# A change to a kernel

A Trainium2 kernel in Tile. Each change is traced through the code before it is run; then its result is given, and at the end why.

## The inputs

From the reference program:

~~~python
D_MODEL = 1024
BATCH = 1
SEQ = 256
DEPTH = 2
HEAD_DIM = 64
BLOCK = 128
WINDOW = 128
A_Q_HEADS = 8
A_KV_HEADS = 2
A_GROUP = A_Q_HEADS // A_KV_HEADS
B_HEADS = 4
B_V_DIM = 2 * HEAD_DIM
D_FF = 2816
RMS_EPS = 1e-6
NEG_INF = -1e30
A_Q_COLS = A_Q_HEADS * HEAD_DIM
A_KV_COLS = A_KV_HEADS * HEAD_DIM
B_QK_COLS = B_HEADS * 2 * HEAD_DIM
B_V_COLS = B_HEADS * B_V_DIM
IN_COLS = A_Q_COLS + 2 * A_KV_COLS + 2 * B_QK_COLS + B_V_COLS
MIX_WIDTH = A_Q_COLS + B_V_COLS
SPLITS = list(np.cumsum([A_Q_COLS, A_KV_COLS, A_KV_COLS, B_QK_COLS, B_QK_COLS]))
kernel_name = "hybrid_swa_sink_diffattn_alibi_macaron"
_drawn_inputs = setup_inputs
def setup_inputs(seed: int = 0) -> dict:
    key = jax.random.key(seed)
    ks = jax.random.split(key, 24)
    f32 = jnp.float32
    def nrm(k, shape, scale):
        return jax.random.normal(k, shape, f32) * scale
    def gain(k, shape):
        return 1.0 + 0.02 * jax.random.normal(k, shape, f32)
    return {
        "x": jax.random.normal(ks[0], (BATCH, SEQ, D_MODEL), f32),
        "ffn1_norm": gain(ks[1], (DEPTH, D_MODEL)),
        "ffn1_w_gate": nrm(ks[2], (DEPTH, D_MODEL, D_FF), D_MODEL ** -0.5),
        "ffn1_w_up": nrm(ks[3], (DEPTH, D_MODEL, D_FF), D_MODEL ** -0.5),
        "ffn1_w_down": nrm(ks[4], (DEPTH, D_FF, D_MODEL), D_FF ** -0.5),
        "mix_norm": gain(ks[5], (DEPTH, D_MODEL)),
        "w_in": nrm(ks[6], (DEPTH, D_MODEL, IN_COLS), D_MODEL ** -0.5),
        "sink": nrm(ks[7], (DEPTH, A_Q_HEADS), 0.5),
        "lam_q1": nrm(ks[8], (DEPTH, HEAD_DIM), 0.1),
        "lam_k1": nrm(ks[9], (DEPTH, HEAD_DIM), 0.1),
        "lam_q2": nrm(ks[10], (DEPTH, HEAD_DIM), 0.1),
        "lam_k2": nrm(ks[11], (DEPTH, HEAD_DIM), 0.1),
        "diff_subln": gain(ks[12], (DEPTH, B_V_DIM)),
        "w_out": nrm(ks[13], (DEPTH, MIX_WIDTH, D_MODEL), MIX_WIDTH ** -0.5),
        "ffn2_norm": gain(ks[14], (DEPTH, D_MODEL)),
        "ffn2_w_gate": nrm(ks[15], (DEPTH, D_MODEL, D_FF), D_MODEL ** -0.5),
        "ffn2_w_up": nrm(ks[16], (DEPTH, D_MODEL, D_FF), D_MODEL ** -0.5),
        "ffn2_w_down": nrm(ks[17], (DEPTH, D_FF, D_MODEL), D_FF ** -0.5),
        "final_norm": gain(ks[18], (D_MODEL,)),
    }
def setup_inputs(seed=0):
    import zlib
    import numpy as np
    out = dict(_drawn_inputs(seed))
    spreads = {}
    factors = {'ffn1_norm': 4.012,
     'sink': 47.0,
     'lam_q1': 2.725,
     'diff_subln': 18.475,
     'ffn2_norm': 5.64,
     'final_norm': 8.422,
     'lam_k2': 4.095}
    for name, (base, spread) in spreads.items():
        noise = np.random.default_rng([zlib.crc32(name.encode()), seed]).standard_normal(out[name].shape)
        drawn = base * np.exp(spread * noise) if base else spread * noise
        out[name] = __import__('jax').numpy.asarray(drawn.astype(out[name].dtype))
    for name, factor in factors.items():
        out[name] = (out[name] * factor).astype(out[name].dtype)
    return out
~~~

## The kernel

This version passes the check below. Parts that the changes do not touch are left out, as marked.

~~~python
import math
from contextlib import ExitStack
import concourse.bass as bass
import concourse.tile as tile
from concourse import mybir
from concourse.masks import make_identity
from concourse._compat import with_exitstack
F32 = mybir.dt.float32
F32R = mybir.dt.float32r
AF = mybir.ActivationFunctionType
ALU = mybir.AluOpType
P = 128
D = 1024
S = 256
DEPTH = 2
FF = 2816
KC = D // P
FC = FF // P
NGRP = FF // 512
HB = 4
EPS = 1e-6
QA, KA, VA, QB, KB, VB = 0, 512, 640, 768, 1280, 1792
BIG = 1e33
# ... lines 24 to 35 stand in the diff
    tp = ctx.enter_context(tc.tile_pool(name="tp", bufs=1))
    ps = ctx.enter_context(tc.tile_pool(name="ps", bufs=1, space=bass.MemoryType.PSUM))
    uid = [0]
    def nm_(s):
        uid[0] += 1
        return f"{s}_{uid[0]}"
    def bank():
        return ps.tile([P, 512], F32, tag="ps", bufs=8, name=nm_("ps"))
    def halves(b):
        return b.rearrange("p (a n) -> p a n", a=2)
    def blk(dt=F32R):
        return s4.tile([P, 2, 512], dt, tag="s4", name=nm_("s4"))
# ... lines 48 to 57 stand in the diff
        def __init__(self, kn, n, moves, key=None, prep=None, src=None, free=None, behind=None):
            self.kn, self.n, self.moves, self.prep = kn, n, moves, prep
            self.behind = behind
            self.key = object() if key is None else key
            self.src = self.key if src is None else src
            self.free = [self.src] if free is None else free
    specs = []
    raws = {}
# ... lines 66 to 68 left out
    def rows(w, c0, n, k0=0, kn=None):
        kn = (w.shape[0] // P if kn is None else kn)
        return w[k0 * P:(k0 + kn) * P, c0:c0 + n].rearrange("(k p) n -> p k n", p=P)
    def plain(w, c0, n, k0=0, kn=None, **how):
# ... lines 73 to 75 left out
    def seven(wg, wu, c0, downs):
# ... lines 77 to 80 left out
        def gather(k, to):
            def add():
                pool.dma_start(raws[to], w[k], accum_op=ALU.add)
            return add
        def plus(x, to):
            def prep():
                for h in (0, 2):
                    x_, t_ = [raws[i][:, h:h + 2] for i in (x, to)]
                    dve.tensor_tensor(t_, t_, x_, op=ALU.add)
            return prep
        def both(*fs):
            def prep():
                for f_ in fs:
                    f_()
# ... lines 95 to 105 left out
    def emit_dma(i):
        s = specs[i]
        raws[s.key] = raw = wp.tile([P, s.kn, s.n], F32, tag="raw", bufs=N_RAW, name=nm_("raw"))
        for dst, src in s.moves(raw):
            if i > 1:
                sp.dma_start(dst, src)
            else:
                for k in range(s.kn):
                    sp.dma_start(dst[:, k:k + 1], src[:, k:k + 1])
                    yield
        if s.behind is not None:
            s.behind()
    def emit_split(i):
        s = specs[i]
        kn, n, raw = s.kn, s.n, raws[s.src]
        hi = wp.tile([P, kn, n], F32R, tag="whi", bufs=N_HI, name=nm_("whi"))
        lo = wp.tile([P, kn, n], F32R, tag="wlo", bufs=N_LO, name=nm_("wlo"))
        loaded[i] = (hi, lo)
        cuts = [0, kn // 2, kn] if i > 1 and (i not in fine or kn < 4) else [kn * j // 4 for j in range(5)]
        for a, b in zip(cuts, cuts[1:]):
            if n == D:
                views = [(t[0][:, a:b, c:c + 512], t[1][:, a:b, c:c + 512], t[2][:, a:b, c:c + 512])
                         for t in [(raw, hi, lo)] for c in (0, 512)]
            elif i not in paired:
                views = [(raw[:, a:b], hi[:, a:b], lo[:, a:b])]
            else:
                views = [(raw.rearrange("p k (s c d) -> p c k s d", s=2, c=2)[:, c, a:b],
                          hi.rearrange("p k (c s d) -> p c k s d", s=2, c=2)[:, c, a:b],
                          lo.rearrange("p k (c s d) -> p c k s d", s=2, c=2)[:, c, a:b]) for c in range(2)]
            for r_, h_, l_ in views:
                act.copy(h_, r_)
                dve.tensor_tensor(l_, r_, f(h_), op=ALU.subtract)
            if i < 2:
                yield
        for k in s.free:
            raws.pop(k)
    def emit_early(i):
# ... lines 143 to 169 stand in the diff
            down = lambda g, h: plain(wd[l], h * 512, 512, 4 * g, 4)
            for k0 in (0, 4):
                specs.extend(plain(w[l], 0, 512, k0, 4) for w in (wg, wu))
            for g in range(1, NGRP):
                downs = [down(g - 1, h) for h in range(2)]
                if g in SEVEN:
                    specs.extend(seven(wg[l], wu[l], g * 512, downs))
                else:
                    specs.extend(plain(w[l], g * 512, 512, k0, 4) for w in (wg, wu) for k0 in (0, 4))
                    specs.extend(downs)
            for k0 in (0, 4):
                def gu_moves(t, k0=k0, ws=(wg[l], wu[l])):
                    return [(t[:, :, h * 256:h * 256 + 256], rows(w, FF - 256, 256, k0, 4)) for h, w in enumerate(ws)]
                specs.append(Step(4, 512, gu_moves))
# ... lines 184 to 189 left out
        for c0 in (KB, KB + 256, QB, QB + 256):
            specs.append(plain(wi, c0, 256))
        specs.append(plain(wi, KA, 256))
        for c in range(2):
            def qa_moves(t, c=c, wi=wi):
                return [(t[:, :, h * P:(h + 1) * P], rows(wi, QA + h * 256 + c * P, P)) for h in range(2)]
            paired.add(len(specs))
            specs.append(Step(KC, 256, qa_moves))
        for k0 in (0, 4):
            specs.append(plain(wi, VB, 512, k0, 4))
        wo = w_out[l]
        for k0 in (4, 6):
            specs.append(plain(wo, 0, D, k0, 2))
        for k0 in (0, 2):
            def o_moves(t, k0=k0, wo=wo):
                return [(t[g * 64:g * 64 + 64], wo[g * 256 + k0 * 64:g * 256 + (k0 + 2) * 64].rearrange("(k p) n -> p k n", p=64))
                        for g in range(2)]
            specs.append(Step(2, D, o_moves))
        fine.update(range(mixed + 2, len(specs)))
# ... lines 209 to 215 stand in the diff
        def squares(self, t, c, n):
# ... lines 217 to 244 stand in the diff
            def make(x, y, op):
                v = tmp().rearrange("p a (c s) -> p (a c) s", c=2)
                dve.tensor_tensor(v, x, y, op=op)
                sm = blk().rearrange("p a (c s) -> p (a c) s", c=2)
                act.copy(sm[:, :, 0:P], v)
                dve.tensor_tensor(sm[:, :, P:S], v, f(sm[:, :, 0:P]), op=ALU.subtract)
                self.sm.append(sm)
                return v
            s1 = make(b1, t1, ALU.subtract)
            s2 = make(s1, t0, ALU.add)
            make(t1, t0, ALU.subtract)
            make(b0, s2, ALU.subtract)
        def quarter(self, t, b):
            def of(k):
                xv = self.xs[2 * b + k // 2][:, k % 2]
                return xv[:, t * P:(t + 1) * P], xv[:, S + t * P:S + (t + 1) * P]
            return of
        def summed(self, i):
            return lambda k: (self.sm[i][:, k, 0:P], self.sm[i][:, k, P:S])
        def stats(self, n=512):
            ms = tmp("ms", 2, (P, 2))
            dve.tensor_reduce(ms, self.ss.rearrange("p t (h q) -> p t h q", q=n // 256)[:, :, :, 0],
                              axis=mybir.AxisListType.X, op=ALU.add)
            dve.tensor_scalar(ms, ms, 1.0 / D, EPS, op0=ALU.mult, op1=ALU.add)
            self.r = tmp("r", 2, (P, 2))
            pool.tensor_tensor(self.r, ms, mhalf[:, 0:2], op=ALU.pow)
            self.hr = tmp("hr", 2, (P, 2))
            dve.tensor_scalar_mul(self.hr, self.r, 0.5)
        def spread(self, sl):
# ... lines 274 to 287 stand in the diff
        for e in early:
            next(e)
    ones = const.tile([P, P], F32, name="ones")
    pool.memset(ones, 1.0)
    mhalf = const.tile([P, 8], F32, name="mhalf")
    pool.memset(mhalf, -0.5)
    gcol = const.tile([P, NG], F32, name="gcol")
    gsl = bank()
    pe.transpose(gsl[:, 0:16], grow1, ident[:16, :16])
# ... lines 297 to 312 stand in the diff
    qscA = const.tile([P, 4], F32, name="qscA")
    qscB = const.tile([P, 4], F32, name="qscB")
# ... lines 315 to 362 stand in the diff
        act.activation(lex, lsum, AF.Exp)
        dve.tensor_tensor(nlam, lex[:, 1], lex[:, 0], op=ALU.subtract)
        for l in range(DEPTH):
            dve.tensor_scalar_add(nlam[:, l:l + 1], nlam[:, l:l + 1], -lam_init[l])
            dve.tensor_scalar_mul(gsub[:, l:l + 1], gcol[:, 48 + l:49 + l], 1.0 - lam_init[l])
    def tokens(accs, xs, w, k0, ks=range(4), first=0, last=KC - 1, order=None):
        hi, lo = w
        for k, t in (order or [(k, t) for k in ks for t in range(2)]):
# ... lines 371 to 379 stand in the diff
    def bc(r, n=2):
        return r.unsqueeze(1).to_broadcast([P, n, S])
    KALL = [(k, k) for k in range(KC)]
    def narrow(acc, w, j, xs, kcs, first, last):
        hi, lo = w
        for i, (wk, xk) in enumerate(kcs):
# ... lines 386 to 399 stand in the diff
        norm.spread(bank())
        return sls
    def ngroup(norm, w):
        sl = halves(bank())
        for j in range(2):
            narrow(sl[:, j], w, j, norm.xs, KALL, True, True)
        return sl
# ... lines 407 to 460 stand in the diff
            u2 = put(flat(), p6, m1, ALU.subtract)
            u3 = put(flat(), p7, u2, ALU.add)
# ... lines 463 to 471 stand in the diff
            up(h, u3, g1, 1)
            p3 = prod(norm.summed(3))
            put(u2, u2, p3, ALU.add)
# ... lines 475 to 495 stand in the diff
        def down(hT, g, h, w):
            tokens(accs[h], [None] * (2 * g) + hT, w, 4 * g, last=(FC - 1, G4 - 1) if final and h else FC - 1)
        gs, us = [bank(), bank()], [bank(), bank()]
# ... lines 499 to 536 stand in the diff
    def ffn_end(parts, last):
        accs, hT, rest = parts
        hT = [None] * (2 * (NGRP - 1)) + hT
        hE = []
        w = {0: weights()}
        def group(h, order, a=None, c=slice(None), first=0):
            tokens(a or accs[h], hT, [t[:, :, c] for t in w[h]], G4, first=first, last=last[h], order=order)
        def tail(h, order=BY_TOKENS, a=None, c=slice(None)):
            tokens(a or accs[h], [None] * (2 * NGRP) + hE, [t[:, h, :, c] for t in w["rest"]], 4 * NGRP, last=last[h], order=order)
        group(0, [(k, t) for k in range(3) for t in range(2)])
# ... lines 547 to 553 stand in the diff
        res = Residual(nxt, parts[0])
        group(1, [(0, t) for t in range(2)])
        tail(0)
# ... lines 557 to 564 stand in the diff
        nxt.late = res.late
    def mix(l, norm, nxt_norm):
        kbs = {}
        den_b = tmp("den_b", 1, (P, HB, 4))
        den_a = tmp("den_a", 1, (P, 4, 4))
        def k_finish(t, n, names):
            kt = blk()
            split(kt[:, :n], t[:, :n])
            for i in range(n):
                kbs[names[i]] = kt[:, i]
        def rmul(sl):
            t = tmp()
            dve.tensor_tensor(t, sl, bc(norm.R), op=ALU.mult)
# ... lines 578 to 586 left out
        def scores(q, kb, dist, slopes, init, den):
            sl = [bank(), bank()]
# ... lines 589 to 607 left out
        def soft_b(h, q):
            den = den_b[:, h]
            e, _ = scores(q, kbs["b", h], distB, [slopeB[h]] * 2, [3e38] * 4, den)
            d2 = den.rearrange("p (t a) -> p a t", a=2)
            r = tmp("rc", 4, (P, 2))
            dve.reciprocal(r, d2[:, 1])
            dve.scalar_tensor_tensor(r, in0=r, scalar=nlam[:, l:l + 1], in1=d2[:, 0], op0=ALU.mult, op1=ALU.mult)
            for t in range(2):
                dve.scalar_tensor_tensor(e[:, t, 0:256], in0=e[:, t, 256:512], scalar=r[:, t:t + 1],
                                         in1=e[:, t, 0:256], op0=ALU.mult, op1=ALU.add)
            return e
        def soft_a(c, q):
            ns = nsnk[:, l, c].rearrange("p t s -> p (t s)")
            den = den_a[:, c]
            e, negm = scores(q, kbs["a"], distA, [slopeA[c], slopeA[c + 4]], [ns[:, n:n + 1] for n in range(4)], den)
            es = tmp("es", 4, (P, 4))
            dve.tensor_tensor(es, negm, snk[:, l, c].rearrange("p t s -> p (t s)"), op=ALU.add)
# ... lines 625 to 631 stand in the diff
        q1 = q_finish(ngroup(norm, weights()), [qscB[:, 2:3], qscB[:, 3:4]])
        a_b = [soft_b(0, q0[0]), soft_b(1, q0[1])]
        tkv = rmul(ngroup(norm, weights()))
        k_finish(tkv, 1, ["a"])
        a_b += [soft_b(2, q1[0]), soft_b(3, q1[1])]
        qA0 = q_finish(ngroup(norm, weights()), [qscA[:, 0:1], qscA[:, 1:2]])
        vsl = halves(bank())
        vA = tmp("vA", 1, (P, 2, P))
        for kc in range(2):
            pe.transpose(vsl[:, kc, 0:P], tkv[:, 1, kc * P:(kc + 1) * P], ident)
        act.copy(vA, vsl[:, :, 0:P])
        qA1 = q_finish(ngroup(norm, weights()), [qscA[:, 2:3], qscA[:, 3:4]])
        p_a = [soft_a(0, qA0[0]), soft_a(1, qA0[1])]
        def keys_first(pick):
            out_ = blk(F32)
            for kc in range(2):
                tsl = bank()
# ... lines 649 to 659 left out
        for k0 in (0, 4):
            hi, lo = weights()
            for k in range(4):
                kk = k0 + k
                xv = norm.xs[kk // 2][:, kk % 2]
                for t in range(2):
                    xh, xl = xv[:, t * P:(t + 1) * P], xv[:, S + t * P:S + (t + 1) * P]
# ... lines 667 to 669 left out
            if k0 == 0:
                p_a += [soft_a(2, qA1[0]), soft_a(3, qA1[1])]
                aT.append(keys_first_b(1))
                pT = [keys_first_a(0)]
        act.activation(vB[:, 0], vsl[0], AF.Copy, scale=norm.r[:, 0:1])
        dve.tensor_scalar_mul(vB[:, 1], vsl[1], norm.r[:, 1:2])
        for c in range(1, 4):
            pT.append(keys_first_a(c))
        oT = [blk() for _ in range(4)]
        osl = [bank() for _ in range(2)]
        for t in range(2):
            for h in range(HB):
                for kc in range(2):
                    c0 = (h % 2) * 256 + t * P
                    pe.matmul(osl[t][:, h * P:(h + 1) * P], lhsT=aT[h // 2][:, kc, c0:c0 + P],
                              rhs=vB[:, kc, h * P:(h + 1) * P], start=kc == 0, stop=kc == 1)
        def turned(o):
# ... lines 687 to 693 stand in the diff
            ss = tmp("ss", 1, (P, 2, HB))
            for t in range(2):
                sq = tmp().rearrange("p a n -> p (a n)")
                act.activation(sq, osl[t], AF.Square)
                dve.tensor_reduce(ss[:, t], sq.rearrange("p (h d) -> p h d", h=HB), axis=mybir.AxisListType.X, op=ALU.add)
            d1 = den_b.rearrange("p h (t a) -> p a t h", a=2)[:, 0]
            dd = tmp("dd", 1, (P, 2, HB))
            dve.scalar_tensor_tensor(dd, in0=d1, scalar=EPS, in1=d1, op0=ALU.mult, op1=ALU.mult)
            dve.scalar_tensor_tensor(ss, in0=ss, scalar=1.0 / P, in1=dd, op0=ALU.mult, op1=ALU.add)
            rb = tmp("rb", 1, (P, 2, HB))
            pool.tensor_tensor(rb.rearrange("p t h -> p (t h)"), ss.rearrange("p t h -> p (t h)"), mhalf, op=ALU.pow)
            on = blk(F32)
            for t in range(2):
                dve.tensor_tensor(on[:, t].rearrange("p (h d) -> p h d", h=HB), osl[t].rearrange("p (h d) -> p h d", h=HB),
                                  rb[:, t].unsqueeze(2).to_broadcast([P, HB, P]), op=ALU.mult)
            for hp, src in enumerate(turned(on)):
                dst = oT[2 + hp]
                act.activation(dst[:, :, 0:S], src, AF.Copy, scale=gsub[:, l:l + 1])
                dve.scalar_tensor_tensor(dst[:, :, S:512], in0=src, scalar=gsub[:, l:l + 1], in1=f(dst[:, :, 0:S]),
                                         op0=ALU.mult, op1=ALU.subtract)
        oa = [bank() for _ in range(2)]
        for t in range(2):
            for c in range(4):
                if (t, c) == (1, 2):
                    norm_b()
# ... lines 719 to 725 stand in the diff
        oan = blk(F32)
        for t in range(2):
            dve.tensor_tensor(oan[:, t].rearrange("p (c a d) -> p c a d", c=4, a=2),
                              oa[t].rearrange("p (c a d) -> p c a d", c=4, a=2),
                              ra[:, :, 2 * t:2 * t + 2].unsqueeze(3).to_broadcast([P, 4, 2, 64]), op=ALU.mult)
        accs = [[bank(), bank()] for _ in range(2)]
# ... lines 732 to 753 stand in the diff
    fss = const.tile([P, 2, 4], F32, name="fss")
    gf = []
    def final_gain():
        gf.append(blk(F32))
        sp.dma_start(gf[0].rearrange("p a n -> p (a n)"), nf.partition_broadcast(P))
        pool.memset(fss, 0.0)
    for l in range(DEPTH):
        final = l == DEPTH - 1
# ... lines 762 to 769 stand in the diff
        if not final:
            norm = Norm((l + 1) * 8)
            ffn_close(parts, norm)
    def close(t, c0, n, acc):
        xv = xk[:, t, c0:c0 + n]
        dve.tensor_tensor(xv, acc, xv, op=ALU.add)
        jk = tmp().rearrange("p a n -> p (a n)")
        act.activation(jk[:, :n], xv, AF.Square, accum_out=fss[:, t, c0 // 256:c0 // 256 + 1])
        if c0 == 0:
            pool.tensor_tensor(xv, xv, gf[0][:, 0], op=ALU.mult)
    def finish(t):
        rf = tmp("rf", 2, (P, 1))
        dve.tensor_reduce(rf, fss[:, t], axis=mybir.AxisListType.X, op=ALU.add)
        dve.tensor_scalar(rf, rf, 1.0 / D, EPS, op0=ALU.mult, op1=ALU.add)
# ... lines 784 to 789 left out
    accs = parts[0]
    group, tail = ffn_end(parts, ((FC - 1), FC - 1))
    dve.tensor_tensor(xk[:, 1, 512:D], xk[:, 1, 512:D], accs[1][1], op=ALU.add)
    group(1, [(k, 0) for k in range(2)])
# ... lines 794 to 796 left out
    group(1, [(k, 0) for k in (2, 3)])
# ... lines 798 to 800 left out
    for c in (0, 256):
        acc = bank()[:, 0:256]
        cols = slice(c, c + 256)
        group(1, [(k, 1) for k in range(4)], [None, acc], cols, G4)
# ... lines 805 to 811 left out
def kernel(**inputs):
# ... lines 813 to 819 left out
    for name in _INS:
        a = _np.ascontiguousarray(inputs[name])
        arrays[f"in_{name}_dram"] = a
        args.append(nc.dram_tensor(f"in_{name}_dram", a.shape, _mybir.dt.from_np(a.dtype), kind="ExternalInput").ap())
    for i, (shape, dtype) in enumerate(_OUTS):
        dt = _mybir.dt.from_np(_np.dtype(dtype))
        args.append(nc.dram_tensor(f"out_{i}_dram", shape, dt, kind="ExternalOutput").ap())
# ... lines 827 to 831 left out
~~~

## The check

Each version is built for the chip and then run in the instruction-level simulator with its race detector on. The run must end, and the outputs must be finite and agree with the reference within bounds. A version can fail by a data race, a semaphore race, a deadlock, NaN or inf, wrong values, a read of memory that it has not written, or a refusal by the build. The simulator fills memory that was never written with NaN and refuses most reads of bytes that still belong to an earlier tile. Tile gives a tile its slot at its first write; tiles of one tag take their slots in the order in which the code first writes them, while other ready work may be reordered; a deadlock over slots is found when the kernel is built.

## Change 1, to the kernel above

~~~diff
--- before.py
+++ after.py
@@ -24,12 +24,25 @@
 LOOK, AHEAD = 2, 8
 N_RAW, N_HI, N_LO = 6, 3, 3
 N_S4 = 16
-SEVEN = (1, 3, 4)
+SEVEN = ()
 @with_exitstack
 def trunk(ctx: ExitStack, tc: tile.TileContext, x, n1, g1, u1, d1, nm, w_in, sink,
           lq1, lk1, lq2, lk2, subln, w_out, n2, g2, u2, d2, nf, out):
     nc = tc.nc
-    pe, act, dve, pool, sp = nc.tensor, nc.scalar, nc.vector, nc.gpsimd, nc.sync
+    pool, sp = nc.gpsimd, nc.sync
+    class Kept:
+        def __init__(self, eng):
+            self.eng = eng
+        def __getattr__(self, name):
+            issue = getattr(self.eng, name)
+            def call(*a, **k):
+                ins = issue(*a, **k)
+                if kept[0]:
+                    tc.keep_in_program_order(ins)
+                return ins
+            return call
+    kept = [True]
+    pe, act, dve = Kept(nc.tensor), Kept(nc.scalar), Kept(nc.vector)
     const = ctx.enter_context(tc.tile_pool(name="const", bufs=1))
     wp = ctx.enter_context(tc.tile_pool(name="wp", bufs=1))
     s4 = ctx.enter_context(tc.tile_pool(name="s4", bufs=N_S4))
@@ -48,10 +61,6 @@
     def tmp(tag="tmp", bufs=5, shape=(P, 2, 256), dt=F32):
         return tp.tile(list(shape), dt, tag=tag, bufs=bufs, name=nm_(tag))
     f = lambda t: t.bitcast(F32)
-    def mm(*a, **k):
-        tc.keep_in_program_order(pe.matmul(*a, **k))
-    def flip(*a):
-        tc.keep_in_program_order(pe.transpose(*a))
     def urgent():
         return tc.high_priority(300)
     class Step:
@@ -143,27 +152,30 @@
         yield from emit_dma(i)
         yield from emit_split(i)
     at = dict(use=0, dma=2, prep=2, split=2)
-    def weights():
+    def ahead(n):
+        n = min(n, len(specs) - 1)
+        while True:
+            if at["split"] <= n and at["prep"] > at["split"]:
+                for _ in emit_split(at["split"]):
+                    pass
+                at["split"] += 1
+            elif at["prep"] <= min(n + 1, len(specs) - 1) and at["dma"] > at["prep"] and \
+                    (specs[at["prep"]].prep is None or at["split"] >= at["prep"]):
+                if specs[at["prep"]].prep is not None:
+                    specs[at["prep"]].prep()
+                at["prep"] += 1
+            elif at["dma"] < min(at["use"] + AHEAD, len(specs)) and (specs[at["dma"]].moves is None or len(raws) < N_RAW):
+                if specs[at["dma"]].moves is not None:
+                    for _ in emit_dma(at["dma"]):
+                        pass
+                at["dma"] += 1
+            else:
+                break
+    def weights(look=LOOK):
         i = at["use"]
         at["use"] += 1
         if i > 1:
-            while True:
-                if at["split"] <= min(i + LOOK, len(specs) - 1) and at["prep"] > at["split"]:
-                    for _ in emit_split(at["split"]):
-                        pass
-                    at["split"] += 1
-                elif at["prep"] <= min(i + LOOK + 1, len(specs) - 1) and at["dma"] > at["prep"] and \
-                        (specs[at["prep"]].prep is None or at["split"] >= at["prep"]):
-                    if specs[at["prep"]].prep is not None:
-                        specs[at["prep"]].prep()
-                    at["prep"] += 1
-                elif at["dma"] < min(i + AHEAD, len(specs)) and (specs[at["dma"]].moves is None or len(raws) < N_RAW):
-                    if specs[at["dma"]].moves is not None:
-                        for _ in emit_dma(at["dma"]):
-                            pass
-                    at["dma"] += 1
-                else:
-                    break
+            ahead(i + look)
         return loaded.pop(i)
     for l in range(DEPTH):
         def ffn_specs(wg, wu, wd):
@@ -209,7 +221,7 @@
         ffn_specs(g2, u2, d2)
     xk = const.tile([P, 2, D], F32, name="xk")
     class Norm:
-        def __init__(self, g0, sums=True):
+        def __init__(self, g0, sums=len(SEVEN) > 0):
             self.g0, self.xs, self.sums = g0, [], sums
             self.xg = []
             self.ss = tmp("nss", 2, (P, 2, 4))
@@ -217,28 +229,27 @@
             j_ = tmp("junk", 1, (P, 512))
             act.activation(j_[:, :n], xk[:, t, c:c + n], AF.Square, accum_out=self.ss[:, t, c // 256:c // 256 + 1])
         def pair(self, j):
+            self.operands(j, self.turn(j))
+        def turn(self, j):
             sl = halves(bank())
             for i in range(2):
                 for t in range(2):
-                    flip(sl[:, i, t * P:(t + 1) * P], xk[:, t, (2 * j + i) * P:(2 * j + i + 1) * P], ident)
-            with urgent():
-                self.operands(j, sl)
+                    pe.transpose(sl[:, i, t * P:(t + 1) * P], xk[:, t, (2 * j + i) * P:(2 * j + i + 1) * P], ident)
+            return sl
+        def operands(self, j, sl):
+            xs = blk()
+            self.xs.append(xs)
+            for i in range(2):
+                g = gcol[:, self.g0 + 2 * j + i:self.g0 + 2 * j + i + 1]
+                act.activation(xs[:, i, 0:S], sl[:, i], AF.Identity, scale=g)
+                dve.scalar_tensor_tensor(xs[:, i, S:512], in0=sl[:, i], scalar=g, in1=f(xs[:, i, 0:S]),
+                                         op0=ALU.mult, op1=ALU.subtract)
             if self.sums:
                 if j % 2 == 0:
                     self.xg.append(blk(F32).rearrange("p a (c s) -> p (a c) s", c=2))
                 for i in range(2):
                     act.activation(self.xg[j // 2][:, j % 2 * 2 + i], sl[:, i], AF.Identity,
                                    scale=gcol[:, self.g0 + 2 * j + i:self.g0 + 2 * j + i + 1])
-                if j == 3:
-                    self.make_sums()
-        def operands(self, j, sl):
-            xs = blk()
-            self.xs.append(xs)
-            for i in range(2):
-                g = gcol[:, self.g0 + 2 * j + i:self.g0 + 2 * j + i + 1]
-                self.last_act = act.activation(xs[:, i, 0:S], sl[:, i], AF.Identity, scale=g)
-                self.last = dve.scalar_tensor_tensor(xs[:, i, S:512], in0=sl[:, i], scalar=g, in1=f(xs[:, i, 0:S]),
-                                                     op0=ALU.mult, op1=ALU.subtract)
         def make_sums(self):
             (t0, t1), (b0, b1) = [(t[:, :, 0:P], t[:, :, P:S]) for t in self.xg]
             self.sm = []
@@ -274,14 +285,14 @@
             dg = tmp("dg", 1, (P, S))
             for t in range(2):
                 dve.tensor_scalar_mul(dg[:, t * P:(t + 1) * P], ident, self.r[:, t:t + 1])
-            mm(sl[:, 0:S], lhsT=ones, rhs=dg, start=True, stop=True)
+            pe.matmul(sl[:, 0:S], lhsT=ones, rhs=dg, start=True, stop=True)
             self.R = tmp("R", 1, (P, S))
             act.copy(self.R, sl[:, 0:S])
     NG = 6 * KC + 2
     grow1 = const.tile([16, P], F32, name="grow1")
     ident = const.tile([P, P], F32, name="ident")
     make_identity(nc, ident)
-    pool.dma_start(grow1, n1.rearrange("l (k p) -> (l k) p", p=P))
+    sp.dma_start(grow1, n1.rearrange("l (k p) -> (l k) p", p=P))
     early = [emit_early(0), emit_early(1)]
     for j in range(4):
         act.dma_start(xk[:, :, j * 256:(j + 1) * 256], x[0].rearrange("(t p) d -> p t d", p=P)[:, :, j * 256:(j + 1) * 256])
@@ -297,16 +308,27 @@
     dve.tensor_copy(gcol[:, 0:16], gsl[:, 0:16])
     norm = Norm(0)
     def take_x(k):
-        if k < 4:
-            norm.pair(k)
-            for e in early * 2 if k < 2 else ():
+        g, u = early
+        if k == 0:
+            for j in (0, 1):
+                sl = norm.turn(j)
+                next(g)
+                norm.operands(j, sl)
+                next(u)
+        elif k == 1:
+            for e in (g, u, g, u):
                 next(e)
-        else:
-            with tc.issue_after(norm.last_act.ins):
-                for t in range(2):
-                    for h in range(2):
-                        norm.squares(t, h * 512, 512)
+            norm.pair(2)
+            ahead(2)
+            norm.pair(3)
+        elif k == 2:
+            ahead(3)
+            for t in range(2):
+                for h in range(2):
+                    norm.squares(t, h * 512, 512)
             norm.stats()
+            if norm.sums:
+                norm.make_sums()
     grow = const.tile([NG - 16, P], F32, name="grow")
     distB = const.tile([P, 2, S], F32, name="distB")
     distA = const.tile([P, 2, S], F32, name="distA")
@@ -315,48 +337,45 @@
     snk = const.tile([P, DEPTH, 4, 2, 2], F32, name="snk")
     snk_in = const.tile([P, DEPTH * 8], F32, name="snk_in")
     nsnk = const.tile([P, DEPTH, 4, 2, 2], F32, name="nsnk")
-    lams = []
     lsum = const.tile([P, 2, DEPTH], F32, name="lsum")
     nlam = const.tile([P, DEPTH], F32, name="nlam")
     gsub = const.tile([P, DEPTH], F32, name="gsub")
     slopeA = [2.0 ** -(h + 1) for h in range(8)]
     slopeB = [2.0 ** -(2 * (h + 1)) for h in range(4)]
     lam_init = [0.8 - 0.6 * math.exp(-0.3 * l) for l in range(DEPTH)]
+    dist_i = s4.tile([P, 2, S], mybir.dt.int32, tag="s4", name="dist_i")
+    lams = blk(F32)
+    lin = lams[:, 0].rearrange("p (i d) -> p i d", i=4)
+    lpr = lams[:, 1, 0:2 * DEPTH * 64].rearrange("p (i d) -> p i d", i=2)
+    for i, g in enumerate((nm, n2)):
+        pool.dma_start(grow[i * 16:(i + 1) * 16], g.rearrange("l (k p) -> (l k) p", p=P))
+    pool.dma_start(grow[32:34], subln)
+    pool.dma_start(snk_in, sink.rearrange("l h -> (l h)").partition_broadcast(P))
+    for i, a in enumerate((lq1, lk1, lq2, lk2)):
+        pool.dma_start(lin[:, i], a.rearrange("l d -> (l d)").partition_broadcast(P))
+    pool.iota(dist_i.rearrange("p a b -> p (a b)"), pattern=[[P, 2], [-1, S]], base=0, channel_multiplier=1)
+    for c in range(4):
+        pool.memset(qscA[0:64, c:c + 1], -0.125 / slopeA[c])
+        pool.memset(qscA[64:128, c:c + 1], -0.125 / slopeA[c + 4])
+        pool.memset(qscB[:, c:c + 1], -0.125 / slopeB[c])
+    sv = snk_in.rearrange("p (l s c) -> p l c s", l=DEPTH, s=2)
+    for t in range(2):
+        for l in range(DEPTH):
+            pool.tensor_copy(snk[:, l, :, t, :], sv[:, l])
+    pool.tensor_scalar(nsnk.rearrange("p a b c d -> p (a b c d)"), snk.rearrange("p a b c d -> p (a b c d)"),
+                       -1.0, 0.0, op0=ALU.mult, op1=ALU.add)
+    for i in range(2):
+        pool.tensor_tensor(lpr[:, i], lin[:, 2 * i], lin[:, 2 * i + 1], op=ALU.mult)
     def attention_constants():
-        for i, g in enumerate((nm, n2)):
-            pool.dma_start(grow[i * 16:(i + 1) * 16], g.rearrange("l (k p) -> (l k) p", p=P))
-        pool.dma_start(grow[32:34], subln)
         gsl = bank()
         pe.transpose(gsl[:, 0:NG - 16], grow, ident[:NG - 16, :NG - 16])
         dve.tensor_copy(gcol[:, 16:NG], gsl[:, 0:NG - 16])
-        dist_i = tmp("junk", 1, (P, 512), mybir.dt.int32)
-        pool.iota(dist_i, pattern=[[P, 2], [-1, S]], base=0, channel_multiplier=1)
         dflat = distB.rearrange("p a b -> p (a b)")
         aflat = distA.rearrange("p a b -> p (a b)")
-        dve.tensor_copy(aflat, dist_i)
+        dve.tensor_copy(aflat, dist_i.rearrange("p a b -> p (a b)"))
         dve.scalar_tensor_tensor(dflat, in0=aflat, scalar=-1.0, in1=aflat, op0=ALU.mult, op1=ALU.max)
         dve.tensor_scalar(aflat, dflat, 128.5, BIG, op0=ALU.is_gt, op1=ALU.mult)
         dve.tensor_tensor(aflat, aflat, dflat, op=ALU.add)
-        for c in range(4):
-            pool.memset(qscA[0:64, c:c + 1], -0.125 / slopeA[c])
-            pool.memset(qscA[64:128, c:c + 1], -0.125 / slopeA[c + 4])
-            pool.memset(qscB[:, c:c + 1], -0.125 / slopeB[c])
-        pool.dma_start(snk_in, sink.rearrange("l h -> (l h)").partition_broadcast(P))
-        sv = snk_in.rearrange("p (l s c) -> p l c s", l=DEPTH, s=2)
-        for t in range(2):
-            for l in range(DEPTH):
-                pool.tensor_copy(snk[:, l, :, t, :], sv[:, l])
-        pool.tensor_scalar(nsnk.rearrange("p a b c d -> p (a b c d)"), snk.rearrange("p a b c d -> p (a b c d)"),
-                           -1.0, 0.0, op0=ALU.mult, op1=ALU.add)
-        lams.append(blk(F32))
-        lin = lams[0][:, 0].rearrange("p (i d) -> p i d", i=4)
-        for i, a in enumerate((lq1, lk1, lq2, lk2)):
-            pool.dma_start(lin[:, i], a.rearrange("l d -> (l d)").partition_broadcast(P))
-    def make_lam():
-        lin = lams[0][:, 0].rearrange("p (i d) -> p i d", i=4)
-        lpr = lams[0][:, 1, 0:2 * DEPTH * 64].rearrange("p (i d) -> p i d", i=2)
-        for i in range(2):
-            pool.tensor_tensor(lpr[:, i], lin[:, 2 * i], lin[:, 2 * i + 1], op=ALU.mult)
         dve.tensor_reduce(lsum.rearrange("p a b -> p (a b)"),
                           lpr.rearrange("p a (l d) -> p (a l) d", l=DEPTH), axis=mybir.AxisListType.X, op=ALU.add)
         lex = const.tile([P, 2, DEPTH], F32, name="lex")
@@ -371,9 +390,9 @@
             kk = k0 + k
             xv = xs[kk // 2][:, kk % 2]
             xh, xl = xv[:, t * P:(t + 1) * P], xv[:, S + t * P:S + (t + 1) * P]
-            mm(accs[t], lhsT=xh, rhs=hi[:, k], start=kk == first, stop=False)
-            mm(accs[t], lhsT=xl, rhs=hi[:, k], start=False, stop=False)
-            mm(accs[t], lhsT=xh, rhs=lo[:, k], start=False, stop=kk == (last if isinstance(last, int) else last[t]))
+            pe.matmul(accs[t], lhsT=xh, rhs=hi[:, k], start=kk == first, stop=False)
+            pe.matmul(accs[t], lhsT=xl, rhs=hi[:, k], start=False, stop=False)
+            pe.matmul(accs[t], lhsT=xh, rhs=lo[:, k], start=False, stop=kk == (last if isinstance(last, int) else last[t]))
     def split(dst, src, scale=None):
         act.copy(dst[:, :, 0:S], src)
         dve.tensor_tensor(dst[:, :, S:512], src, f(dst[:, :, 0:S]), op=ALU.subtract)
@@ -386,14 +405,13 @@
             wh = hi[:, wk, j * P:(j + 1) * P]
             wl = lo[:, wk, j * P:(j + 1) * P]
             xv = xs[xk // 2][:, xk % 2]
-            mm(acc, lhsT=wh, rhs=xv[:, 0:S], start=first and i == 0 and j == 0, stop=False)
-            mm(acc, lhsT=wh, rhs=xv[:, S:512], start=False, stop=False)
-            mm(acc, lhsT=wl, rhs=xv[:, 0:S], start=False, stop=last and i == len(kcs) - 1 and j == 1)
+            pe.matmul(acc, lhsT=wh, rhs=xv[:, 0:S], start=first and i == 0 and j == 0, stop=False)
+            pe.matmul(acc, lhsT=wh, rhs=xv[:, S:512], start=False, stop=False)
+            pe.matmul(acc, lhsT=wl, rhs=xv[:, 0:S], start=False, stop=last and i == len(kcs) - 1 and j == 1)
     def first_groups(norm, ws):
         sls = [halves(bank()) for _ in ws]
         for k in range(0, KC, 2):
-            if k:
-                norm.late(k // 2 + 1)
+            norm.late(k // 2)
             for w, sl in zip(ws, sls):
                 for j in range(2):
                     narrow(sl[:, j], w, j, norm.xs, KALL[k:k + 2], k == 0, k == KC - 2)
@@ -407,54 +425,57 @@
     class Residual:
         def __init__(self, nxt, accs):
             self.nxt, self.accs = nxt, accs
-        def add(self, h, t):
-            xv = xk[:, t, h * 512:(h + 1) * 512]
-            with urgent():
-                dve.tensor_tensor(xv, xv, self.accs[h][t], op=ALU.add)
-        def turn(self, h):
-            for j in (2 * h, 2 * h + 1):
-                self.nxt.pair(j)
+        def add(self, h, t, c=None):
+            a, b = (0, 512) if c is None else (c * 256, c * 256 + 256)
+            xv = xk[:, t, h * 512 + a:h * 512 + b]
+            dve.tensor_tensor(xv, xv, self.accs[h][t][:, a:b], op=ALU.add)
+        def squares(self, h):
             for t in range(2):
                 self.nxt.squares(t, h * 512, 512)
         def late(self, k):
-            if k == 2:
-                self.turn(1)
-            elif k == 3:
+            if k == 1:
+                self.nxt.pair(2)
+                self.nxt.pair(3)
+                self.squares(1)
+            elif k == 2:
                 self.nxt.stats()
+                if self.nxt.sums:
+                    self.nxt.make_sums()
     def ffn(norm, aside=None, before=None, final=False):
-        def gate(acc, t):
-            g = tmp().rearrange("p a n -> p (a n)")
-            n = acc.shape[1]
-            with urgent():
-                act.activation(g[:, :n], acc, AF.Silu, scale=norm.r[:, t:t + 1])
-            return g[:, :n]
+        def silu(out_, acc, t):
+            act.activation(out_, acc, AF.Silu, scale=norm.r[:, t:t + 1])
+            return out_
+        def gate(gs):
+            g = []
+            for t in range(2):
+                n = gs[t].shape[1]
+                g.append(silu(tmp().rearrange("p a n -> p (a n)")[:, :n], gs[t], t))
+            return g
         def up(h, acc, g, t):
             n = acc.shape[1]
-            with urgent():
-                dve.scalar_tensor_tensor(h[:, t, :n], in0=acc, scalar=norm.hr[:, t:t + 1], in1=g, op0=ALU.mult, op1=ALU.mult)
+            dve.scalar_tensor_tensor(h[:, t, :n], in0=acc, scalar=norm.hr[:, t:t + 1], in1=g, op0=ALU.mult, op1=ALU.mult)
+        def hidden(g, us):
+            h = blk(F32)
+            for t in range(2):
+                up(h, us[t], g[t], t)
+            return h
         def prod(xo):
             hi, lo = weights()
             acc = bank()
             for k in range(4):
                 xh, xl = xo(k)
-                mm(acc, lhsT=xh, rhs=hi[:, k], start=k == 0, stop=False)
-                mm(acc, lhsT=xl, rhs=hi[:, k], start=False, stop=False)
-                mm(acc, lhsT=xh, rhs=lo[:, k], start=False, stop=k == 3)
+                pe.matmul(acc, lhsT=xh, rhs=hi[:, k], start=k == 0, stop=False)
+                pe.matmul(acc, lhsT=xl, rhs=hi[:, k], start=False, stop=False)
+                pe.matmul(acc, lhsT=xh, rhs=lo[:, k], start=False, stop=k == 3)
             return acc
         def by_seven(h, g):
             flat = lambda: tmp().rearrange("p a n -> p (a n)")
             def put(o, x, y, op):
-                with urgent():
-                    dve.tensor_tensor(o, x, y, op=op)
+                dve.tensor_tensor(o, x, y, op=op)
                 return o
-            def silu(g, t):
-                with urgent():
-                    act.activation(g, g, AF.Silu, scale=norm.r[:, t:t + 1])
-                return g
             p1 = prod(norm.quarter(0, 0))
             m1 = flat()
-            with urgent():
-                act.copy(m1, p1)
+            act.copy(m1, p1)
             p7 = prod(norm.summed(2))
             hT = turn(h, 2)
             p6 = prod(norm.summed(1))
@@ -463,9 +484,11 @@
             down(hT, g - 1, 0, weights())
             h = blk(F32)
             p2 = prod(norm.quarter(0, 1))
-            g0 = silu(put(m1, p2, m1, ALU.add), 0)
+            g0 = put(m1, p2, m1, ALU.add)
+            silu(g0, g0, 0)
             p4 = prod(norm.quarter(1, 1))
-            g1 = silu(put(flat(), p4, u3, ALU.subtract), 1)
+            g1 = put(flat(), p4, u3, ALU.subtract)
+            silu(g1, g1, 1)
             p5 = prod(norm.summed(0))
             put(u3, u3, p5, ALU.subtract)
             put(u2, u2, p5, ALU.subtract)
@@ -475,21 +498,15 @@
             up(h, u2, g0, 0)
             down(hT, g - 1, 1, weights())
             return h
-        def hidden(gs, us):
-            h = blk(F32)
-            for t in range(2):
-                up(h, us[t], gate(gs[t], t), t)
-            return h
         def turn(hs, n):
             out_ = []
             for i in range(n):
                 sl = halves(bank())
                 for c in range(2):
                     for t in range(2):
-                        flip(sl[:, c, t * P:(t + 1) * P], hs[:, t, (2 * i + c) * P:(2 * i + c + 1) * P], ident)
+                        pe.transpose(sl[:, c, t * P:(t + 1) * P], hs[:, t, (2 * i + c) * P:(2 * i + c + 1) * P], ident)
                 hb = blk()
-                with urgent():
-                    split(hb, sl)
+                split(hb, sl)
                 out_.append(hb)
             return out_
         accs = [[bank(), bank()] for _ in range(2)]
@@ -499,38 +516,39 @@
         if before is None:
             before = norm.late
         before(0)
-        ws = (weights(), weights())
+        ws = (weights(), weights(LOOK - 1))
         for k in (0, 2):
-            before(k // 2 + 1)
+            if k:
+                before(1)
             for sl, w in zip((gs, us), ws):
                 tokens(sl, norm.xs, w, 0, (k, k + 1))
-        before(3)
-        for sl in (gs, us):
-            tokens(sl, norm.xs, weights(), 4)
-        before(4)
-        h = hidden(gs, us)
-        for g in range(1, NGRP):
-            if g == 3 and aside is not None:
-                with tc.issue_after(norm.last.ins):
-                    aside()
-            if g in SEVEN:
-                h = by_seven(h, g)
+        before(2)
+        tokens(gs, norm.xs, weights(), 4)
+        g = gate(gs)
+        tokens(us, norm.xs, weights(), 4)
+        h = hidden(g, us)
+        for n in range(1, NGRP):
+            if n == 3 and aside is not None:
+                aside()
+            if n in SEVEN:
+                h = by_seven(h, n)
                 continue
             gs = [bank(), bank()]
             tokens(gs, norm.xs, weights(), 0)
             hT = turn(h, 2)
             tokens(gs, norm.xs, weights(), 4)
+            g = gate(gs)
             us = [bank(), bank()]
             for k0 in (0, 4):
                 tokens(us, norm.xs, weights(), k0)
-            h = hidden(gs, us)
+            h = hidden(g, us)
             for hh in range(2):
-                down(hT, g - 1, hh, weights())
+                down(hT, n - 1, hh, weights())
         gu = [bank(), bank()]
         tokens(gu, norm.xs, weights(), 0)
         hT = turn(h, 2)
         tokens(gu, norm.xs, weights(), 4)
-        h = hidden([b[:, 0:256] for b in gu], [b[:, 256:512] for b in gu])
+        h = hidden(gate([b[:, 0:256] for b in gu]), [b[:, 256:512] for b in gu])
         return accs, hT, lambda: turn(h, 1)
     BY_TOKENS = [(k, t) for t in range(2) for k in range(2)]
     G4 = 4 * (NGRP - 1)
@@ -547,7 +565,7 @@
         hE.extend(rest())
         group(0, [(3, t) for t in range(2)])
         w["rest"] = [t.rearrange("p k (h n) -> p h k n", h=2) for t in weights()]
-        w[1] = weights()
+        w[1] = weights(LOOK - 1)
         return group, tail
     def ffn_close(parts, nxt):
         group, tail = ffn_end(parts, (FC - 1, G4 + 3))
@@ -557,8 +575,12 @@
         for t in range(2):
             res.add(0, t)
         tail(1)
-        group(1, [(k, t) for k in (1, 2) for t in range(2)])
-        res.turn(0)
+        group(1, [(1, t) for t in range(2)])
+        for j in range(2):
+            nxt.pair(j)
+        res.squares(0)
+        group(1, [(2, t) for t in range(2)])
+        ahead(at["use"] + LOOK - 1)
         group(1, [(3, t) for t in range(2)])
         for t in range(2):
             res.add(1, t)
@@ -625,7 +647,8 @@
             act.activation(es, es, AF.Exp)
             dve.tensor_tensor(den, den, es, op=ALU.add)
             return e
-        s0, s1 = first_groups(norm, (weights(), weights()))
+        s0, s1 = first_groups(norm, (weights(), weights(LOOK - 1)))
+        kept[0] = False
         k_finish(rmul(s0), 2, [("b", 0), ("b", 1)])
         k_finish(rmul(s1), 2, [("b", 2), ("b", 3)])
         q0 = q_finish(ngroup(norm, weights()), [qscB[:, 0:1], qscB[:, 1:2]])
@@ -687,7 +710,7 @@
             tsl = [bank(), bank()]
             for c in range(4):
                 for t in range(2):
-                    flip(tsl[c // 2][:, (c % 2) * 256 + t * P:(c % 2) * 256 + (t + 1) * P],
+                    pe.transpose(tsl[c // 2][:, (c % 2) * 256 + t * P:(c % 2) * 256 + (t + 1) * P],
                                  o[:, t, c * P:(c + 1) * P], ident)
             return [halves(b) for b in tsl]
         def norm_b():
@@ -719,7 +742,7 @@
                 for a in range(2):
                     for kc in range(2):
                         c0 = a * 256 + t * P
-                        mm(oa[t][:, c * P + a * 64:c * P + a * 64 + 64], lhsT=pT[c][:, kc, c0:c0 + P],
+                        pe.matmul(oa[t][:, c * P + a * 64:c * P + a * 64 + 64], lhsT=pT[c][:, kc, c0:c0 + P],
                                   rhs=vA[:, kc, a * 64:a * 64 + 64], start=kc == 0, stop=kc == 1)
         ra = tmp("ra", 1, (P, 4, 4))
         dve.reciprocal(ra, den_a)
@@ -732,22 +755,27 @@
         res = Residual(nxt_norm, accs)
         def out_part(w, k0, h, order=None):
             tokens(accs[h], oT, [t.rearrange("p k (h n) -> p h k n", h=2)[:, h] for t in w], k0, range(2), 4, 3, order)
+        kept[0] = True
         w = weights()
         for h in range(2):
             out_part(w, 4, h)
         for cp, src in enumerate(turned(oan)):
             split(oT[cp], src)
+        for k0 in (6, 0):
+            w = weights()
+            for h in range(2):
+                out_part(w, k0, h)
         w = weights()
-        for h in range(2):
-            out_part(w, 6, h)
-        ws = [weights(), weights()]
-        out_part(ws[0], 0, 0)
-        out_part(ws[1], 2, 0, BY_TOKENS)
-        for t in range(2):
-            res.add(0, t)
-        out_part(ws[0], 0, 1)
-        res.turn(0)
-        out_part(ws[1], 2, 1, BY_TOKENS)
+        out_part(w, 2, 0, BY_TOKENS)
+        for c in range(2):
+            for t in range(2):
+                res.add(0, t, c)
+        out_part(w, 2, 1, [(0, 0), (1, 0)])
+        nxt_norm.pair(0)
+        out_part(w, 2, 1, [(0, 1)])
+        nxt_norm.pair(1)
+        out_part(w, 2, 1, [(1, 1)])
+        res.squares(0)
         for t in range(2):
             res.add(1, t)
         nxt_norm.late = res.late
@@ -762,8 +790,6 @@
         parts = ffn(norm, attention_constants, take_x) if l == 0 else ffn(norm)
         norm_m = Norm(16 + l * 8, False)
         ffn_close(parts, norm_m)
-        if l == 0:
-            make_lam()
         norm2 = Norm(32 + l * 8)
         mix(l, norm_m, norm2)
         parts = ffn(norm2, final_gain if final else None, final=final)
~~~

### Trace

1. The hunks, in order.
- `SEVEN = ()`; `Kept` wraps `nc.tensor`, `nc.scalar`, `nc.vector`, and `kept[0]` switches ordering on or off.
- `mm` and `flip` are removed.
- `ahead(n)` is cut out of `weights`, which gains `look`. This touches tags `raw` (6), `whi` (3), `wlo` (3).
- `Norm`: `sums` defaults to False, `pair` is divided into `turn` and `operands`, and `make_sums` is called elsewhere.
- `spread` uses `pe.matmul`; `grow1` is loaded on `sp`.
- `take_x` has three stages. Attention constants load before the first FFN, with `dist_i` and `lams` in tag `s4` (16).
- `tokens` and `narrow` use `pe.matmul`; `first_groups` calls `late(k // 2)`.
- `Residual`, `gate`, `hidden`, the `ffn` loop, `ffn_end` and `ffn_close` are reordered.
- `mix` sets `kept[0]` False after `first_groups` and True before the output projection, which is reordered.
- The call to `make_lam` is gone.

2. Names. `kept = [True]` follows the class but precedes any call, so the closure finds it. `make_lam` disappears and its body from `lsum` on becomes the tail of `attention_constants`: `lsum`, `lex`, `nlam`, `gsub`. `gsub` reads `gcol[:, 48 + l]`, written by `dve.tensor_copy(gcol[:, 16:NG], ...)` earlier in that function (NG = 50). `norm.last`, `res.turn`, `before(3)` and `before(4)` have no printed use left. Unprinted lines could use a removed name; nothing shown says so.

3. Does the spec order still meet the uses with `SEVEN = ()`? The first four specs are wg/0, wu/0, wg/4, wu/4. `ffn` takes `ws` = (wg/0, wu/0), then `tokens(gs, ..., weights(), 4)` and `tokens(us, ..., weights(), 4)`. For n = 1 to 4 (NGRP = 5) the specs are wg/0, wg/4, wu/0, wu/4, down 0, down 1. The loop takes gs/0, gs/4, us/0, us/4, then `down(hT, n - 1, hh, weights())`. Then come two `gu` steps, and both orders agree. The output specs are 4, 6, 0, 2, and the uses are 4, then `for k0 in (6, 0)`, then 2.

4. The early generators. Each has four yields in `emit_dma` (kn = 4) and four in `emit_split`. The x loop takes four. `take_x(0)` calls `next(g)` and `next(u)` for j = 0, 1, which makes six, and `(g, u, g, u)` makes eight. No generator is exhausted. `loaded[0]` and `loaded[1]` are set inside `before(0)`, ahead of `loaded.pop`. Tokens k = 0, 1 read quarters 0, 1 and xs[0]. Tokens k = 2, 3 follow `before(1)`, which writes quarters 2, 3, and use xs[1] from `take_x(0)`. The raws of 0 and 1 are never popped because the code after the eighth yield does not run, so `len(raws) < N_RAW` leaves four in flight.

5. `ahead(2)` with use = 2: the split cannot run because prep = 2 is not above 2, and prep cannot run because dma = 2. The third branch has 2 < 10 and len(raws) = 2, so DMA 2 is emitted. Then prep goes to 3 and split 2 runs. It ends with raws full, each new DMA coming after the split that popped a raw. No step here can be read before its DMA.

6. Could program order on PE, ACT and DVE lock against three `whi` slots? A split of n needs the uses of n - 3 earlier in the code.
- `take_x(2)`: `ahead(3)` needs 0, whose four k have been used.
- `weights()` i = 2 splits 4 and needs 1, which is used. i = 3 splits 5 and needs 2, used in `tokens(gs, ..., 4)`.
- `ffn_end`: with rest = r, `weights()` splits r + 2 and needs r - 1, finished by `group(0, [(3, t) ...])` printed before it. `weights(LOOK - 1)` at r + 1 stays at r + 2.
- `ffn_close`: `ahead(at["use"] + LOOK - 1)` is r + 3 and needs r, used by `tail(0)` and `tail(1)`.
- `mix`: the first `weights()` at r + 2 splits r + 4 and needs r + 1, ended by `group(1, [(3, t) ...])`. The second stays there because of `LOOK - 1`.
- At the last FFN `min(n, len(specs) - 1)` clamps.
Every printed wait therefore points backwards.

7. The same question for PSUM's eight banks. The FFN loop holds 4 `accs`, 2 `gs` and 2 from `turn`, which is 8. `us` is first written after `gate(gs)` and after the `split` of both turn banks, so four are free by then. At n = 3 `attention_constants` adds one bank to 4, since the previous `gs` and `us` were read by `gate` and `up`. In the output projection there are 4 `accs` plus 2 turned, and `oa` is read by `oan` earlier. `pair(0)` comes after `res.add(0, ...)`, so 3 or 4 are live. In `first_groups` there are 2 plus a pair. None exceeds 8.

8. `s4`: `lams` and `dist_i` are two long-lived slots up to n = 3. With them stand 4 xs, `h`, 2 `hT` and the next `h`, about 10 of 16; no `xg` or `sm` exist any more. `tmp` (5): `gate` holds two. `dist_i` is [P, 2, 256] int32, 2 KiB in a 4 KiB slot. `lin` is 4 x 128 = 512 columns and `lpr` is 256, in separate halves of `lams`.

9. Norm operands. `late(1)` writes pairs 2 and 3 and `squares(1)`, before k = 2 in `first_groups`, which needs only xs[1]. `late(2)` runs `stats`, before `spread`. In the FFN, `before(1)` and `before(2)` do the same ahead of `gate`, which reads `norm.r`. `squares(0)` comes in `ffn_close` and `mix` after `add(0, t)`. Columns 0 and 2 of `ss` are exactly those `stats` picks. In `mix`, `add(0, t, c)` covers 0:256 and 256:512 for both t before `pair(0)` and `pair(1)`.

10. Accumulation flags. `out_part(w, 2, 1, ...)` runs (0,0), (1,0), (0,1), (1,1), with the stop at kk = 3 last for each t. In `ffn_close`, h = 1 takes its tail before the last k of its group, and `last` is G4 + 3, so the stop is at the true end. The start stays at kk = 0.

11. Is unkept `narrow` safe? It has `start=first and i == 0 and j == 0` for two halves of one bank, and `ngroup` now runs with `kept[0]` False. If j = 1 overtook the start matmul, its bits would be cleared and a partial sum lost; the Trainium skill's PSUM page says `first_mm` clears the whole bank's bits in the quadrants written. Tile tracks dependences by bank and gives two TensorE instructions on one bank queue order. The passing `osl` loop was already unkept, with a start per h in one shared bank, so it needs the same order. The exact behaviour of the builder here remains the weakest point.

12. Operands and engines. `pool.iota`, `pool.memset`, `pool.tensor_copy` and `pool.tensor_tensor` all touch SBUF only. The Trainium skill's DMA page gives plain loads to SP, so `grow1` on `sp` is legal. `act.dma_start` now passes through `keep_in_program_order`; it returns an instruction as the others do, and no printed line forbids it.

13. Weighing. No slot count exceeds its limit, every spec meets its use, and each moved read has its writer before it. The riskiest access is j = 1 of `narrow` under `kept[0] = False`, closed by bank-level ordering of the tile that `sl = halves(bank())` gives. Second is an unprinted line or helper unfit for `Kept`. The forecast is a pass; if that is mistaken, wrong values or a build refusal would be likeliest.

Verdict before the run: it passes the check (chance of passing: 80 in 100).

### Result

The version passed the check. It also gave the right result on a Trainium2 chip.

## Why change 1 passed

A near version deadlocked:

~~~text
DeadlockException: Deadlock detected!
Tile whi_208_1513 (needed by I-1515, InstTensorCopy from kernel.py::39) is waiting for a slot of tag 'whi' of pool 'wp' (bufs=3); all of that tag's slots are held by whi_190_1404, whi_199_1480, whi_205_1500.
Tile raw_237_1756 (needed by I-1757, InstDMACopy from kernel.py::120) is waiting for a slot of tag 'raw' of pool 'wp' (bufs=6); all of that tag's slots are held by raw_187_1370, raw_192_1410, raw_201_1486, raw_207_1510, raw_210_1523, raw_231_1681.
If the tiles on a line above must be live at the same time, raise bufs= for their tag or give some of them another tag.
[cut]
~~~

From that version to this one:

~~~diff
--- before.py
+++ after.py
@@ -517,5 +517,5 @@
             before = norm.late
         before(0)
-        ws = (weights(), weights())
+        ws = (weights(), weights(LOOK - 1))
         for k in (0, 2):
             if k:
@@ -648,5 +648,5 @@
             dve.tensor_tensor(den, den, es, op=ALU.add)
             return e
-        s0, s1 = first_groups(norm, (weights(), weights()))
+        s0, s1 = first_groups(norm, (weights(), weights(LOOK - 1)))
         kept[0] = False
         k_finish(rmul(s0), 2, [("b", 0), ("b", 1)])
~~~

`whi` has three slots (`N_HI` = 3), so splitting step n needs the readers of step n - 3 done. The riskiest place is an opening that takes two weight steps before using either. With operands i and i+1, plain `weights()` twice would write the split of i+3 in advance, and that split needs the slot of i.

In `first_groups` the readers of i go through all the K-tiles and need the operands that `late(1)` makes in `pair(2)` and `pair(3)`, with `act.activation`. `kept[0]` is still True, so ACT keeps program order: the split's `act.copy(h_, r_)` stands ahead of those activations and waits for matmuls that wait for them. In the `ffn` opening the two steps hold only K-tiles 0 to 3, whose operands come from the earlier pairs 0 and 1, so this circle does not close there. `weights(LOOK - 1)` stops at i+2, which fits the three slots.

The near version lacks exactly that argument. Its message shows an InstTensorCopy waiting for a `whi` slot with all three held. The copy is likely the extra split. The message does not name the opening; by the code it is that of `mix`, and the low tile numbers suggest the first `mix`. The `raw` line is likely a consequence, since a blocked split keeps its raw. The rule comes from the code and the message.

The trace in hindsight. The forecast was right. Step 6 decided it: it states the n - 3 rule and says of `mix` that the second call "stays there because of `LOOK - 1`". It leaves out the opening of the FFN after `mix`. That holds too: with m the last mix step, the first call splits m+3 and needs m, already used, and the second adds none.

Step 10 is false for the output projection in "The start stays at kk = 0": `out_part` passes `first` = 4, and its first call uses k0 = 4.

Step 13 ranks `narrow` as riskiest; the near run shows the look-ahead was. Its "closed by bank-level ordering" means queue order only: Tile gives two TensorE accesses to one bank of a tile queue order, as step 11 says, and for `narrow` that is enough. Step 11's doubt about unkept `narrow` and step 12's about `act.dma_start` are settled for this build by the check and the chip run. Steps 2 and 13 left unprinted lines open.

To carry over. When a change keeps an engine in program order, check each place that takes several buffers before using any: the look-ahead split must not need a slot whose readers wait for later work on that same engine.
